# A change to a kernel

A Trainium2 kernel in raw Bass. Each change is traced through the code before it is run; then its result is given, and at the end why.

## The inputs

From the reference program:

~~~python
D_MODEL = 2048
BATCH = 1
SEQ = 512
DEPTH = 1
CHUNK = 64
D_MIX = D_MODEL
SB_HEADS = 8
SB_HEAD_DIM = 128
D_SB = SB_HEADS * SB_HEAD_DIM
POOL_WINDOWS = (2, 4, 8, 16)
POOL_GROUPS = len(POOL_WINDOWS)
D_POOL = D_MIX - D_SB
POOL_GROUP = D_POOL // POOL_GROUPS
D_IN = 4 * D_SB + 2 * D_POOL
Q_BLOCK = 128
EPS = 1e-6
kernel_name = "hybrid_stickbreak_pool_block"
_drawn_inputs = setup_inputs
def setup_inputs(seed: int = 0) -> dict:
    key = jax.random.key(seed)
    ks = jax.random.split(key, 8)
    x = jax.random.normal(ks[0], (BATCH, SEQ, D_MODEL), jnp.float32)
    pre_norm_gain = 1.0 + 0.05 * jax.random.normal(ks[1], (DEPTH, D_MODEL), jnp.float32)
    w_in = jax.random.normal(ks[2], (DEPTH, D_MODEL, D_IN), jnp.float32) * D_MODEL ** -0.5
    w_pool = jax.random.normal(ks[3], (DEPTH, POOL_GROUPS, POOL_GROUP, POOL_GROUP), jnp.float32) * POOL_GROUP ** -0.5
    pool_scale = 1.0 + 0.1 * jax.random.normal(ks[4], (DEPTH, D_POOL), jnp.float32)
    w_out = jax.random.normal(ks[5], (DEPTH, D_MIX, D_MODEL), jnp.float32) * D_MIX ** -0.5
    post_norm_gain = 1.0 + 0.05 * jax.random.normal(ks[6], (DEPTH, D_MODEL), jnp.float32)
    return {"x": x, "pre_norm_gain": pre_norm_gain, "w_in": w_in, "w_pool": w_pool,
            "pool_scale": pool_scale, "w_out": w_out, "post_norm_gain": post_norm_gain}
def setup_inputs(seed=0):
    import zlib
    import numpy as np
    out = dict(_drawn_inputs(seed))
    spreads = {}
    factors = {}
    for name, (base, spread) in spreads.items():
        noise = np.random.default_rng([zlib.crc32(name.encode()), seed]).standard_normal(out[name].shape)
        drawn = base * np.exp(spread * noise) if base else spread * noise
        out[name] = __import__('jax').numpy.asarray(drawn.astype(out[name].dtype))
    for name, factor in factors.items():
        out[name] = (out[name] * factor).astype(out[name].dtype)
    return out
~~~

## The kernel

This version passes the check below. Parts that the changes do not touch are left out, as marked.

~~~python
from contextlib import ExitStack
import concourse.bass as bass
from concourse import mybir
F32 = mybir.dt.float32
F32R = mybir.dt.float32r
ACT = mybir.ActivationFunctionType
ALU = mybir.AluOpType
AX_X = mybir.AxisListType.X
P = 128
BANK = 512
SEQ = 512
D = 2048
KT = D // P
HEADS = 8
HD = 128
D_SB = HEADS * HD
# ... lines 17 to 19 left out
TT = SEQ // P
CHUNK = 2048
KC = CHUNK // BANK
KK = KT // KC
PER_HEAD = 5
HEAD_CHUNKS = PER_HEAD * HEADS
OUT_CHUNKS = (D // BANK) * KK
SCALE = float(HD) ** -0.5
EPS = 1e-6
WIDTH = [SEQ - P * b for b in range(TT)]
# ... lines 30 to 35 stand in the diff
OPERAND = KH * SEQ
QUARTER = KH * P
UNITS = HEAD_CHUNKS // 2
UNIT_KINDS = PER_HEAD
LAST_UNIT = UNITS - 1
V_STEPS = KT
V_ORDER = [k + half for k in range(KH) for half in (0, KH)]
# ... lines 43 to 56 left out
PAIRS = KH // 2
# ... lines 58 to 63 left out
LATE_OF = {kind: t for t, kind in enumerate(LATE)}
LAST = LATE_OF[5, 0]
SPLIT_ORDER = list(range(LAST - PAIRS)) + [t for q in range(PAIRS) for t in (LAST - PAIRS + q, LAST + q)]
SPLIT_AT = {t: n for n, t in enumerate(SPLIT_ORDER)}
# ... lines 68 to 96 left out
def hybrid_layer(nc, xT, x, pre_gain, w_v, w_heads, w_pool, pool_scale, w_out, post_gain, out):
    with ExitStack() as ctx:
        def sb(name, shape, dt=F32, scope=ctx):
            return scope.enter_context(nc.sbuf_tensor(name, shape, dt))
        def sem(name):
            return ctx.enter_context(nc.semaphore(name))
        with ExitStack() as early:
            fill = sb("fill", [P, P], scope=early)
        with ExitStack() as early:
            sb("x_rows_pad", [P, 5 * OPERAND], scope=early)
            x_rows = sb("x_rows", [P, TT * D], scope=early)
        a_ops = sb("a_ops", [P, PRODUCTS * OPERAND], F32R)
        mix = sb("mix", [P, KT * SEQ])
        with ExitStack() as heads:
            raw = sb("raw", [P, RAW_SLOTS * QUARTER], scope=heads)
        with ExitStack() as heads:
            raw_lo = sb("raw_lo", [P, RAW_SLOTS * QUARTER], F32R, heads)
        sb("raw_kept", [P, RAW_SLOTS * QUARTER])
        with ExitStack() as outs:
            sb("w_hi_pad", [P, (HI_SLOTS - 1) * QUARTER], scope=outs)
            o_sum = [sb(f"o_sum{i}", [P, SEQ], scope=outs) for i in range(2)]
        w_hi = sb("w_hi", [P, HI_SLOTS * QUARTER], F32R)
        neg_tri = sb("neg_tri", [P, P], F32R)
        neg_ones = sb("neg_ones", [P, P], F32R)
# ... lines 121 to 135 left out
        with ExitStack() as values:
            x_hi = [sb(f"x_hi{i}", [P, SEQ], F32R, values) for i in range(X_SLOTS)]
            x_lo = [sb("x_lo0", [P, SEQ], F32R, values)]
            sum1 = sb("sum1", [P, SEQ], scope=values)
            sum2 = sb("sum2", [P, SEQ], scope=values)
            x_lo += [sb(f"x_lo{i}", [P, SEQ], F32R, values) for i in range(1, X_SLOTS)]
            rstd_rows = sb("rstd_rows", [P, SEQ], scope=values)
        with ExitStack() as outs:
            o_hi3 = sb("o_hi3", [P, CHUNK], F32R, outs)
            o_lo3 = sb("o_lo3", [P, CHUNK], F32R, outs)
        with ExitStack() as outs:
            post_gain_rows = sb("post_gain_rows", [P, D], scope=outs)
            with ExitStack() as more:
                raw_more = sb("raw_more", [P, 2 * QUARTER], scope=more)
            raw_more_lo = sb("raw_more_lo", [P, 2 * QUARTER], F32R, outs)
        with ExitStack() as heads:
            tri_lo = sb("tri_lo", [P, TRI_COLS], F32R, heads)
            tri_hi = sb("tri_hi", [P, TRI_COLS], F32R, heads)
        with ExitStack() as heads:
            tri = sb("tri", [P, TRI_COLS], scope=heads)
        with ExitStack() as heads:
            q_hi = sb("q_hi", [P, SEQ], F32R, heads)
            q_lo = sb("q_lo", [P, SEQ], F32R, heads)
            k_hi = sb("k_hi", [P, SEQ], F32R, heads)
            k_lo = sb("k_lo", [P, SEQ], F32R, heads)
            wp_lo = sb("wp_lo", [P, 2 * P], F32R, heads)
            wp_hi = sb("wp_hi", [P, 2 * P], F32R, heads)
        with ExitStack() as heads:
            sb("q_pad", [P, SEQ], scope=heads)
            q_raw = sb("q_raw", [P, SEQ], scope=heads)
            sb("k_pad", [P, SEQ], scope=heads)
            k_raw = sb("k_raw", [P, SEQ], scope=heads)
            wp_raw = sb("wp_raw", [P, 2 * P], scope=heads)
        sb("tri_kept", [P, 2 * TRI_COLS])
        v_hi = sb("v_hi", [P, SEQ], F32R)
        v_lo = sb("v_lo", [P, SEQ], F32R)
        with ExitStack() as heads:
            cumsum = sb("cumsum", [P, MAX_WINDOW + SEQ], scope=heads)
# ... lines 174 to 179 stand in the diff
        with ExitStack() as outs:
            raw_last_lo = sb("raw_last_lo", [P, QUARTER], F32R, outs)
        gate_work = sb("gate_work", [P, SEQ])
        with ExitStack() as heads:
            later_lo = sb("later_lo", [P, HALF], F32R, heads)
# ... lines 185 to 190 stand in the diff
            return ps[:, i * BANK:(i + 1) * BANK]
        scores = ps[:, 0:TRI_COLS]
        Y = 3
        ACC = 4
        POOL = 6
        V_BANK = ((ACC, ACC + 1, 2, 0), (1, Y, POOL, POOL + 1))
# ... lines 197 to 217 left out
        w_split = sem("w_split")
# ... lines 219 to 221 left out
        step_done = sem("step_done")
# ... lines 223 to 237 left out
        folded = sem("folded")
        qk_hi_done = sem("qk_hi_done")
        qk_ready = sem("qk_ready")
        scores_done = sem("scores_done")
        z_abs = sem("z_abs")
        z_exp = sem("z_exp")
        z_ln = sem("z_ln")
        softplus_done = sem("softplus_done")
# ... lines 246 to 251 stand in the diff
        v_hi_done = sem("v_hi_done")
        v_ready = sem("v_ready")
        wp_hi_done = sem("wp_hi_done")
        wp_ready = sem("wp_ready")
        logits_done = sem("logits_done")
        weights_exp = sem("weights_exp")
# ... lines 258 to 274 left out
        pool_done = sem("pool_done")
# ... lines 276 to 315 left out
        beside = ps[:, (ACC + 2) * BANK:(ACC + 2) * BANK + 1]
        last_tile = ps[:, (ACC + 1) * BANK:(ACC + 2) * BANK + 1]
        def rows_part(s, a, b):
            at = (KH + 2 * s) * SEQ + a if a < D // 2 else 2 * s * SEQ + a - D // 2
# ... lines 320 to 327 left out
        def late_raw(t, lo=False):
# ... lines 329 to 382 left out
        def unit_chunks(u):
            i, r = u // UNIT_KINDS, u % UNIT_KINDS
            h0, h1 = 2 * i, 2 * i + 1
# ... lines 386 to 391 left out
        def unit_tiles(u):
            i, r = u // UNIT_KINDS, u % UNIT_KINDS
            h0, h1 = 2 * i, 2 * i + 1
# ... lines 395 to 406 left out
        def _(sp):
# ... lines 408 to 416 left out
            def load_v(i):
                if i >= RAW_SLOTS:
                    sp.wait_ge(step_done, i - RAW_SLOTS + 1)
# ... lines 420 to 423 left out
            for g in range(2):
                sp.dma_start(raw[:, g * BANK:(g + 1) * BANK],
                             w_v[g * KK][:, 0:BANK]).then_inc(w0_loaded[g], 16)
# ... lines 427 to 480 left out
            for j in range(RAW_SLOTS):
                sp.wait_ge(step_done, step_of(LAST_UNIT, j) + 1)
# ... lines 483 to 512 left out
        def _(act):
            act.dma_start(pre_gain_col[:, :], pre_gain).then_inc(gain_loaded, 16)
            act.preload_act_table_set("natural_log_exp_and_others")
            def x_hi_of(i):
                k = V_ORDER[i]
                act.wait_ge(x_loaded[i], 16)
                if i >= X_SLOTS:
                    act.wait_ge(step_done, i - X_SLOTS + 1)
                act.activation(x_hi[i % X_SLOTS][:, :], mix_tile(k), ACT.Copy,
                               scale=pre_gain_col[:, k:k + 1]).then_inc(x_hi_done, 1)
            def w_hi_of(g):
# ... lines 524 to 535 left out
                if g >= HI_SLOTS:
                    act.wait_ge(step_done, g - HI_SLOTS + 1)
                act.activation(hi_slot(g), raw_slot(raw, slot), ACT.Copy).then_inc(w_hi_done, 1)
# ... lines 539 to 542 left out
            def pairs(t, q, half, tok):
# ... lines 544 to 552 left out
            def a_hi_of(q, op):
                dst = operand(0, op, q)
                if op in (A11, A12, A22):
                    act.wait_ge(hn_done, 4 * (q + 1))
                    half, tok = {A11: (0, 0), A12: (1, 0), A22: (1, 1)}[op]
                    act.activation(dst, pairs(mix, q, half, tok), ACT.Copy).then_inc(a_hi_done, 1)
                    return
                act.wait_ge(a_summed, 4 * q + (R1, S2, S3, S4).index(op) + 1)
                if op == S3:
                    act.activation(dst, pairs(mix, q, 0, 1), ACT.Copy).then_inc(a_hi_done, 1)
                else:
                    act.activation(dst, split3((sum2 if op == S2 else sum1)[:, :]),
                                   ACT.Copy).then_inc(a_hi_done, 1)
            def v_drain(g, s):
                if (s, g) == (TT - 1, 1):
                    act.wait_ge(step_done, V_STEPS)
# ... lines 569 to 571 left out
                dst = mix[:, g * KC * SEQ:(g + 1) * KC * SEQ].rearrange(
# ... lines 573 to 578 left out
            act.activation(w_hi[:, 0:BANK], raw[:, 0:BANK], ACT.Copy).then_inc(w0_hi_done, 1)
            act.wait_ge(w0_loaded[1], 16)
            act.activation(w_hi[:, BANK:2 * BANK], raw[:, BANK:2 * BANK], ACT.Copy).then_inc(w_hi_done, 1)
# ... lines 582 to 592 left out
            for i in range(2, V_STEPS):
                if i == 2:
                    act.wait_ge(rstd_turned, 1)
                    for to in (2, 3):
                        for q in range(QUADRANTS):
                            act.activation(rstd_part(to, q), turned_part(q), ACT.Copy).then_inc(rstd_spread, 1)
# ... lines 599 to 617 left out
            def copy_out(u, p):
                act.wait_ge(step_done, step_of(u, p) + 1)
                src = product_bank(step_of(u, p))
                r, h = u % UNIT_KINDS, u // UNIT_KINDS * 2 + u % UNIT_KINDS // 2 - 1
                if p == 0:
                    if r in (2, 4):
                        act.wait_ge(v_ready, h + 1)
                    act.activation(p0_copy(u), src, ACT.Copy).then_inc(copied, 1)
                elif p == 1:
                    if u > 0:
                        act.wait_ge(folded, 3 * u)
                    act.activation(p1_neg[:, :], src, ACT.Copy, scale=-1.0).then_inc(copied, 1)
                elif p == 2:
                    if r in (2, 4):
                        act.wait_ge(u_mixed, h + 1)
                    act.activation(p2_copy(u), src, ACT.Copy, scale=-1.0).then_inc(copied, 1)
                else:
                    act.wait_ge(folded, 3 * u + 3)
                    act.activation(unit_tiles(u)[0][:, HALF:SEQ], src[:, HALF:SEQ],
                                   ACT.Copy).then_inc(copied, 1)
            def k_hi_of(h, u):
                act.wait_ge(folded, 3 * u + 2)
                act.activation(k_hi[:, :], k_raw[:, :], ACT.Copy).then_inc(qk_hi_done, 1)
            def q_hi_of(h, u):
                act.wait_ge(combined, 4 * u + 4)
                act.activation(q_hi[:, :], q_raw[:, :], ACT.Copy, scale=SCALE).then_inc(qk_hi_done, 1)
            def softplus_exp(h):
                act.wait_ge(scores_done, h + 1)
                act.activation(tri[:, :], scores, ACT.Abs).then_inc(z_abs, 1)
                act.wait_ge(z_abs, h + 1)
                act.activation(tri[:, :], tri[:, :], ACT.Exp, scale=-1.0).then_inc(z_exp, 1)
            def softplus_ln(h):
                act.wait_ge(z_exp, h + 1)
                act.activation(tri[:, :], tri[:, :], ACT.Ln, bias=1.0).then_inc(z_ln, 1)
            def softplus_hi_of(h):
                act.wait_ge(softplus_masked, 2 * h + 2)
# ... lines 654 to 664 stand in the diff
            def weights_hi_of(h):
                act.wait_ge(weights_masked, 2 * h + 2)
                act.activation(tri_hi[:, :], tri[:, :], ACT.Copy).then_inc(weights_hi, 1)
            def v_hi_of(h):
                if h == 0:
                    act.wait_ge(v_drained, 2 * TT)
                else:
                    act.wait_ge(y_done, h)
                act.activation(v_hi[:, :], mix_tile(h), ACT.Copy).then_inc(v_hi_done, 1)
            def gate_softplus(h, which):
# ... lines 675 to 678 left out
                else:
                    act.wait_ge(folded, 3 * u + 2)
                if n:
                    act.wait_ge(gate_done, n)
                src = mix_tile(h if which else HEADS + h)
# ... lines 684 to 692 left out
            def mixed_hi_of(z):
                act.wait_ge(u_mixed, z + 1)
                act.activation(mixed_hi[:, :], work[:, :], ACT.Copy).then_inc(mixed_hi_done, 1)
            def wp_hi_of(z):
                act.wait_ge(wp_loaded, 16 * (z + 1))
                act.activation(wp_hi[:, :], wp_raw[:, :], ACT.Copy).then_inc(wp_hi_done, 1)
            def mix_hi_of(k):
                act.wait_ge(step_done, step_of(LAST_UNIT, k // 4) + 1)
                if k < HEADS:
                    act.wait_ge(y_free, k + 1)
                else:
                    act.wait_ge(pool_free, k - HEADS + 1)
                act.activation(mix_part(k, 0), mix_tile(k), ACT.Copy).then_inc(mix_hi_done, 1)
            def o_hi_of(n):
                if n < OUT_SLOTS - 1:
                    act.wait_ge(step_done, step_of(LAST_UNIT, 4 + n) + 1)
                elif n == OUT_SLOTS - 1:
                    act.wait_ge(y_done, HEADS)
                else:
                    act.wait_ge(o_chunk_done, n - OUT_SLOTS + 1)
                for b in range(2):
                    j = 2 * n + b
                    act.wait_ge(raw_loaded[half_slot(j)], TURN["half", j])
                    act.activation(out_weights(0, n % OUT_SLOTS)[:, b * QUARTER:(b + 1) * QUARTER],
                                   raw_slot(raw, half_slot(j)), ACT.Copy).then_inc(o_hi_done, 1)
            for u in range(UNITS):
                i, r = u // UNIT_KINDS, u % UNIT_KINDS
# ... lines 720 to 726 stand in the diff
                    if 0 < step_of(u, p) - V_STEPS < STEPS - V_STEPS - 2:
                        w_hi_of(step_of(u, p) + 2)
                    if u == 0 and p in (1, 3, 4):
                        for s in {1: (2, 3), 3: (0, 1), 4: (2, 3)}[p]:
                            v_drain(int(p > 1), s)
                    if r == 0:
                        if i > 0:
# ... lines 734 to 739 stand in the diff
                                gate_softplus(h0 - 1, 1)
                            if p == 5:
                                gate_sigmoid(h0 - 1, 1)
                        if p == 4:
                            v_hi_of(h0)
                        if p == 6:
                            k_hi_of(h0, u)
                    if r == 1:
                        if p == 0:
                            q_hi_of(h0, u - 1)
                        if p == 2:
                            softplus_exp(h0)
# ... lines 752 to 757 stand in the diff
                    if r == 2:
                        if p == 1:
                            weights_exp_of(h0)
                        if p == 2:
                            weights_hi_of(h0)
                        if p == 3:
                            mixed_hi_of(2 * i)
                        if p == 5:
                            v_hi_of(h1)
                        if p == 6:
                            gate_softplus(h0, 0)
                    if r == 3:
# ... lines 770 to 777 left out
                        if p == 6:
                            k_hi_of(h1, u)
                    if r == 4:
                        if p == 0:
                            q_hi_of(h1, u - 1)
                        if p == 2:
                            softplus_exp(h1)
                        if p == 3:
                            softplus_ln(h1)
                            wp_hi_of(2 * i + 1)
# ... lines 788 to 793 stand in the diff
                            if last:
                                o_hi_of(1)
                            gate_softplus(h1, 0)
                    if last:
                        if p == 1:
                            mix_hi_of(0)
# ... lines 800 to 806 left out
            h = HEADS - 1
            copy_out(LAST_UNIT, 6)
# ... lines 809 to 821 left out
            def s_hi_of(q, op):
# ... lines 823 to 829 left out
                act.activation(s_operand(0, op, q), src, ACT.Copy).then_inc(s_hi_done, 1)
            def s3_hi_of(q):
                act.wait_ge(late_done, PAIRS)
                act.wait_ge(s_summed, 3 * q + 3)
                act.activation(s3_operand(0, q), mix_pair(q, 0, 1), ACT.Copy).then_inc(s3_hi_done, 1)
            def late_hi_of(t):
# ... lines 836 to 844 left out
                if t < HI_SLOTS:
                    act.wait_ge(step_done, STEPS)
# ... lines 847 to 852 left out
                act.activation(late_hi(t), late_raw(t), ACT.Copy).then_inc(late_hi_done, 1)
# ... lines 854 to 884 left out
            def keep_of(p, i):
# ... lines 886 to 890 left out
                if p == 0:
                    act.activation(rows_tile_of(i, 3), form_bank(0, i), ACT.Copy).then_inc(kept, 1)
# ... lines 893 to 926 left out
        def _(dve):
# ... lines 928 to 936 left out
            def x_lo_of(i):
                k = V_ORDER[i]
                dve.wait_ge(x_hi_done, i + 1)
                dve.scalar_tensor_tensor(x_lo[i % X_SLOTS][:, :], mix_tile(k), pre_gain_col[:, k:k + 1],
                                         x_hi[i % X_SLOTS][:, :].bitcast(F32),
                                         ALU.mult, ALU.subtract).then_inc(x_split, 1)
            def w_lo_of(g):
                dve.wait_ge(w_hi_done, g + 1)
                slot = step_slot(g)
                dve.tensor_tensor(raw_slot(raw_lo, slot), raw_slot(raw, slot), hi_slot(g).bitcast(F32),
                                  ALU.subtract).then_inc(w_split, 1)
            def w_sum(u, p):
                if p == 2:
                    dve.wait_ge(step_done, step_of(u - 1, 5) + 1 if u else 15)
# ... lines 951 to 953 left out
                else:
                    dve.wait_ge(step_done, step_of(u - 1, 6) + 1 if u else 16)
# ... lines 956 to 958 left out
                dve.tensor_tensor(raw_slot(raw, ROLE[u][p]), raw_slot(raw, ROLE[u][a]),
                                  raw_slot(raw, ROLE[u][b]), ALU.add).then_inc(w_summed, 1)
            def pairs(t, q, half, tok):
# ... lines 962 to 970 left out
            def hn_of(q):
# ... lines 972 to 979 left out
                dve.tensor_tensor(split3(sum1[:, :]), pairs(mix, q, 1, 1), pairs(mix, q, 0, 1),
                                  ALU.subtract).then_inc(a_summed, 1)
            def a_sums(q):
                dve.wait_ge(a_summed, 4 * q + 1)
                dve.scalar_tensor_tensor(split3(sum2[:, :]), split3(sum1[:, :]), -1.0,
                                         pairs(mix, q, 0, 0), ALU.mult,
                                         ALU.subtract).then_inc(a_summed, 1)
                a21 = pairs(mix, q, 0, 1)
                dve.tensor_tensor(a21, pairs(mix, q, 0, 0), a21, ALU.subtract).then_inc(a_summed, 1)
            def a_sum4(q):
                dve.wait_ge(a_split, PRODUCTS * q + R1 + 1)
                dve.wait_ge(a_summed, 4 * q + 2)
                dve.scalar_tensor_tensor(split3(sum1[:, :]), pairs(mix, q, 1, 0), -1.0,
                                         split3(sum2[:, :]), ALU.mult,
                                         ALU.subtract).then_inc(a_summed, 1)
            def a_lo_of(q, op):
                dve.wait_ge(a_hi_done, PRODUCTS * q + op + 1)
                hi, lo = operand(0, op, q).bitcast(F32), operand(1, op, q)
                if op in (A11, A12, A22, S3):
                    half, tok = {A11: (0, 0), A12: (1, 0), A22: (1, 1), S3: (0, 1)}[op]
                    dve.tensor_tensor(lo, pairs(mix, q, half, tok), hi, ALU.subtract).then_inc(a_split, 1)
                else:
                    dve.tensor_tensor(lo, split3((sum2 if op == S2 else sum1)[:, :]), hi,
                                      ALU.subtract).then_inc(a_split, 1)
# ... lines 1004 to 1006 left out
            dve.tensor_tensor(raw_lo[:, 0:BANK], raw[:, 0:BANK], w_hi[:, 0:BANK].bitcast(F32),
                              ALU.subtract).then_inc(w0_split, 1)
            dve.wait_ge(w_hi_done, 1)
            dve.tensor_tensor(raw_lo[:, BANK:2 * BANK], raw[:, BANK:2 * BANK],
                              w_hi[:, BANK:2 * BANK].bitcast(F32), ALU.subtract).then_inc(w_split, 1)
# ... lines 1012 to 1025 left out
            dve.tensor_scalar(ms_col[:, :], ss_col[:, :], 1.0 / D, EPS, ALU.mult,
                              ALU.add).then_inc(ms_ready, 1)
# ... lines 1028 to 1062 left out
            def fold_c22(u):
                n2 = unit_tiles(u)[1]
                dve.wait_ge(combined, 4 * u + 2)
                dve.wait_ge(folded, 3 * u + 1)
                dve.tensor_tensor(n2[:, HALF:SEQ], p1_neg[:, 0:HALF], p1_neg[:, HALF:SEQ],
                                  ALU.add).then_inc(folded, 1)
            def combine(u, p):
                n1, n2 = unit_tiles(u)
                r, h = u % UNIT_KINDS, u // UNIT_KINDS * 2 + u % UNIT_KINDS // 2 - 1
                dve.wait_ge(step_done, step_of(u, p) + 1)
                src = product_bank(step_of(u, p))
                if p == 3:
# ... lines 1075 to 1079 left out
                    dve.tensor_tensor(n2, p2_copy(u), src, ALU.subtract).then_inc(combined, 1)
                    dve.wait_ge(combined, 4 * u + 1)
                    dve.tensor_tensor(n2[:, 0:HALF], n2[:, 0:HALF], n2[:, HALF:SEQ],
                                      ALU.add).then_inc(folded, 1)
                elif p == 4:
                    dve.tensor_tensor(p1_neg[:, :], p1_neg[:, :], src, ALU.subtract).then_inc(combined, 1)
                    if u < LAST_UNIT:
                        fold_c22(u)
                elif p == 5:
                    kept = p0_copy(u)
                    dve.tensor_tensor(kept, kept, src, ALU.add).then_inc(combined, 1)
# ... lines 1091 to 1093 left out
                    dve.tensor_tensor(n1[:, 0:HALF], kept[:, 0:HALF], kept[:, HALF:SEQ],
                                      ALU.add).then_inc(folded, 1)
                else:
                    dve.wait_ge(copied, 4 * u + 4)
                    dve.tensor_tensor(n1[:, HALF:SEQ], src[:, 0:HALF], n1[:, HALF:SEQ],
                                      ALU.add).then_inc(combined, 1)
            def k_lo_of(h):
                dve.wait_ge(qk_hi_done, 2 * h + 1)
                dve.tensor_tensor(k_lo[:, :], k_raw[:, :], k_hi[:, :].bitcast(F32),
                                  ALU.subtract).then_inc(qk_ready, 1)
            def q_lo_of(h):
                dve.wait_ge(qk_hi_done, 2 * h + 2)
                dve.scalar_tensor_tensor(q_lo[:, :], q_raw[:, :], SCALE, q_hi[:, :].bitcast(F32),
                                         ALU.mult, ALU.subtract).then_inc(qk_ready, 1)
            def softplus_of(h):
                dve.wait_ge(z_ln, h + 1)
                dve.scalar_tensor_tensor(tri[:, :], scores, 0.0, tri[:, :],
                                         ALU.max, ALU.add).then_inc(softplus_done, 1)
            def later_sum_of(h, u):
                if h == HEADS - 1:
# ... lines 1114 to 1133 stand in the diff
                                  ALU.subtract).then_inc(weights_ready, 1)
            def v_lo_of(h):
                dve.wait_ge(v_hi_done, h + 1)
                dve.tensor_tensor(v_lo[:, :], mix_tile(h), v_hi[:, :].bitcast(F32),
                                  ALU.subtract).then_inc(v_ready, 1)
            def y_of(h):
# ... lines 1140 to 1142 left out
            def gate_logsig_of(h, which):
                dve.wait_ge(gate_ln, 2 * h + which + 1)
                src = mix_tile(h if which else HEADS + h)
                dve.scalar_tensor_tensor(gate_work[:, :], src, 0.0, gate_work[:, :],
                                         ALU.min, ALU.subtract).then_inc(gate_logsig, 1)
            def gate_of(h, which):
                dve.wait_ge(gate_sig, 2 * h + which + 1)
                tile = mix_tile(h if which else HEADS + h)
                dve.tensor_tensor(tile, tile, gate_work[:, :], ALU.mult).then_inc(gate_done, 1)
            def u_window_of(z):
                u = z // 2 * UNIT_KINDS + 1
# ... lines 1154 to 1159 stand in the diff
                    dve.wait_ge(vec_const, VEC + 2 + GROUPS)
                dve.tensor_tensor_scan(cumsum[:, MAX_WINDOW:], ones_col[:, 0:1].to_broadcast([P, SEQ]),
                                       src, 0.0, ALU.mult, ALU.add).then_inc(u_summed, 1)
                lagged = MAX_WINDOW - WINDOWS[z // 2]
                dve.wait_ge(u_summed, z + 1)
                dve.tensor_tensor(work[:, :], cumsum[:, MAX_WINDOW:], cumsum[:, lagged:lagged + SEQ],
                                  ALU.subtract).then_inc(u_window, 1)
            def u_mixed_of(z):
# ... lines 1168 to 1173 left out
                dve.scalar_tensor_tensor(work[:, :], work[:, :], 1.0 / WINDOWS[i], mix_tile(HEADS + z),
                                         ALU.mult, ALU.subtract).then_inc(u_mixed, 1)
            def mixed_lo_of(z):
                dve.wait_ge(mixed_hi_done, z + 1)
                dve.tensor_tensor(mixed_lo[:, :], work[:, :], mixed_hi[:, :].bitcast(F32),
                                  ALU.subtract).then_inc(mixed_ready, 1)
            def wp_lo_of(z):
                dve.wait_ge(wp_hi_done, z + 1)
                dve.tensor_tensor(wp_lo[:, :], wp_raw[:, :], wp_hi[:, :].bitcast(F32),
                                  ALU.subtract).then_inc(wp_ready, 1)
            def pool_of(i, t):
                rows = mix_tile(HEADS + 2 * i + t)
                if i == 0 and t == 0:
                    dve.wait_ge(scale_loaded, 16)
                dve.wait_ge(pool_done, 2 * i + 2)
# ... lines 1189 to 1191 left out
            def mix_lo_of(k):
                dve.wait_ge(mix_hi_done, MIX_ORDER.index(k) + 1)
                dve.tensor_tensor(mix_part(k, 1), mix_tile(k), mix_part(k, 0).bitcast(F32),
                                  ALU.subtract).then_inc(mix_split, 1)
            def o_lo_of(n):
                for b in range(2):
# ... lines 1198 to 1200 left out
                    dve.tensor_tensor(out_weights(1, n % OUT_SLOTS)[:, cols],
                                      raw_slot(raw, half_slot(j)),
                                      out_weights(0, n % OUT_SLOTS)[:, cols].bitcast(F32),
                                      ALU.subtract).then_inc(o_split, 1)
            for u in range(UNITS):
                i, r = u // UNIT_KINDS, u % UNIT_KINDS
                h0, h1 = 2 * i, 2 * i + 1
# ... lines 1208 to 1317 left out
            def s_sums(q):
                if q == 0:
                    dve.wait_ge(y_free, HEADS)
                    dve.wait_ge(pool_free, 2 * GROUPS)
                    dve.wait_ge(mix_split, KT)
                    dve.wait_ge(step_done, STEPS)
# ... lines 1324 to 1326 left out
                dve.tensor_tensor(sum_pair(o_sum[0]), mix_pair(q, 1, 1), a21,
                                  ALU.subtract).then_inc(s_summed, 1)
                dve.wait_ge(s_summed, 3 * q + 1)
                dve.scalar_tensor_tensor(sum_pair(o_sum[1]), sum_pair(o_sum[0]), -1.0, a11,
                                         ALU.mult, ALU.subtract).then_inc(s_summed, 1)
                dve.tensor_tensor(a21, a11, a21, ALU.subtract).then_inc(s_summed, 1)
            def s4_sums(q):
                t = sum_pair(o_sum[q % 2])
                dve.wait_ge(s_split, 2 * PAIRS + max(q - 1, 0))
                dve.tensor_tensor(t, mix_pair(q, 1, 1), mix_pair(q, 1, 0), ALU.subtract).then_inc(s_summed, 1)
                dve.wait_ge(s_summed, 3 * PAIRS + 2 * q + 1)
                dve.tensor_tensor(t, t, mix_pair(q, 0, 1), ALU.add).then_inc(s_summed, 1)
            def s_lo_of(q, op):
                dve.wait_ge(s_hi_done, 2 * PAIRS + q + 1 if op == 3 else 2 * q + op)
                src = o_sum[q % 2] if op == 3 else o_sum[op - 1]
                dve.tensor_tensor(s_operand(1, op, q), sum_pair(src), s_operand(0, op, q).bitcast(F32),
                                  ALU.subtract).then_inc(s_split, 1)
# ... lines 1344 to 1359 left out
            def rows_gain(s, dc):
                gain = post_gain_rows[:, dc * BANK:(dc + 1) * BANK]
                dst = rows_tile_of(s, dc)
# ... lines 1363 to 1448 left out
            def row_final(s):
# ... lines 1450 to 1453 left out
                for a, b in FINAL:
# ... lines 1455 to 1462 left out
                    dve.scalar_tensor_tensor(rows, rows, out_rstd[:, s:s + 1], residual,
                                             ALU.mult, ALU.add).then_inc(final_done, 1)
# ... lines 1465 to 1468 left out
            for n, s in enumerate(TAIL_ROWS):
                dve.tensor_reduce(out_ms[:, s:s + 1], out_ss[:, 4 * s:4 * s + 3], AX_X,
                                  ALU.add).then_inc(out_summed, 1)
                dve.wait_ge(out_summed, 2 + 2 * n + 1)
                dve.tensor_scalar(out_ms[:, s:s + 1], out_ms[:, s:s + 1], D * EPS, None,
                                  ALU.add).then_inc(out_summed, 1)
# ... lines 1475 to 1488 left out
        def _(pool):
# ... lines 1490 to 1493 left out
            pool.tensor_copy(neg_ones[:, :], fill[:, :]).then_inc(pool_const, 1)
# ... lines 1495 to 1505 left out
            def add_b(u, p, done):
# ... lines 1507 to 1511 left out
                pool.dma_start(raw_slot(raw, slot), w_heads[unit_chunks(u)[1]][:, a:a + QUARTER],
                               accum_op=ALU.add).then_inc(done, 16)
# ... lines 1514 to 1529 left out
            pool.wait_ge(weights_exp, HEADS)
            mask(weights_masked)
            def add_late(p, q):
                t = LATE_OF[p, q]
                pool.wait_ge(raw_loaded[late_slot(t)], TURN["late", t])
                pool.dma_start(late_raw(t), out_weights_of(3, q if p == 1 else PAIRS + q),
                               accum_op=ALU.add).then_inc((late_t1 if p == 1 else late_t3)[q], 16)
# ... lines 1537 to 1555 left out
        def _(pe):
# ... lines 1557 to 1562 left out
            def values_step(i):
                slot = i % RAW_SLOTS
                hi, lo = hi_slot(i), raw_slot(raw_lo, slot)
                xh, xl = x_hi[i % X_SLOTS], x_lo[i % X_SLOTS]
                if i == 0:
                    for g in range(2):
                        pe.wait_ge(*((w0_hi_done, 1) if g == 0 else (w_hi_done, 1)))
                        pe.wait_ge(x_hi_done, 1)
                        for s in range(TT):
                            pe.matmul(bank(V_BANK[g][s]), xh[:, s * P:(s + 1) * P],
                                      hi[:, g * BANK:(g + 1) * BANK], start=True, stop=False,
                                      skip_group_check=True)
                    pe.wait_ge(x_split, 1)
                    for g in range(2):
                        pe.wait_ge(*((w0_split, 1) if g == 0 else (w_split, 1)))
                        for s in range(TT):
                            cols = slice(g * BANK, (g + 1) * BANK)
                            pe.matmul(bank(V_BANK[g][s]), xh[:, s * P:(s + 1) * P], lo[:, cols],
                                      start=False, stop=False, skip_group_check=True)
                            mm = pe.matmul(bank(V_BANK[g][s]), xl[:, s * P:(s + 1) * P], hi[:, cols],
                                           start=False, stop=False, skip_group_check=True)
                    mm.then_inc(step_done, 1)
                    return
                if i < V_STEPS - 1:
                    def one(s, g, x, w):
                        return pe.matmul(bank(V_BANK[g][s]), x[:, s * P:(s + 1) * P],
                                         w[:, g * BANK:(g + 1) * BANK], start=False, stop=False,
                                         skip_group_check=True)
                    pe.wait_ge(x_hi_done, i + 1)
                    pe.wait_ge(w_hi_done, i + 1)
                    for s in range(TT):
                        for g in range(2):
                            one(s, g, xh, hi)
                    pe.wait_ge(x_split, i + 1)
                    for s in range(TT):
                        for g in range(2):
                            one(s, g, xl, hi)
                    pe.wait_ge(w_split, i + 1)
                    for s in range(TT):
                        for g in range(2):
                            mm = one(s, g, xh, lo)
                    mm.then_inc(step_done, 1)
                    return
                pe.wait_ge(x_split, i + 1)
                pe.wait_ge(w_split, i + 1)
                for s in range(TT):
                    for g in range(2):
                        mm = three(bank(V_BANK[g][s]), both((xh, xl), s * P, (s + 1) * P),
                                   both((hi, lo), g * BANK, (g + 1) * BANK), False, True)
                        if (s, g) != (TT - 1, 1):
                            mm.then_inc(v_rows_done, 1)
                mm.then_inc(step_done, 1)
            pe.wait_ge(pool_const, POOL_CONSTS)
            for _ in range(WARM):
                pe.matmul(bank(V_BANK[1][TT - 1]).rearrange("p (a b) -> p a b", a=TT), neg_tri[:, :],
                          neg_ones[:, :].unsqueeze(1).to_broadcast([P, TT, P]), start=True, stop=True,
                          skip_group_check=True)
            for i in range(V_STEPS):
                values_step(i)
            def product(u, p):
# ... lines 1623 to 1627 left out
                        pe.wait_ge(v_drained, p + 1)
                if p in (0, 1) and u:
                    pe.wait_ge(combined, 4 * u + p - 1)
                if p in (2, 3, 4):
                    pe.wait_ge(copied, 4 * u + p - 1)
                if p in (5, 6):
# ... lines 1634 to 1649 stand in the diff
                if h == 0:
                    pe.wait_ge(v_drained, 2 * TT)
                pe.wait_ge(qk_ready, 2 * h + 2)
                for b in range(TT):
                    a, z = tri_part(b)
                    mm = three(ps[:, a:z], both((k_hi, k_lo), b * P, (b + 1) * P),
                               both((q_hi, q_lo), b * P, SEQ), b < 3, False)
                mm.then_inc(scores_done, 1)
            def suffix_sums(h):
# ... lines 1659 to 1686 stand in the diff
                if h:
                    pe.wait_ge(y_free, h)
                for b in range(TT):
                    a, z = tri_part(b)
                    mm = three(bank(Y)[:, b * P:], both((v_hi, v_lo), b * P, (b + 1) * P),
                               both((tri_hi, tri_lo), a, z), b == 0, b == TT - 1)
                mm.then_inc(y_done, 1)
            def pool_tiles(z):
# ... lines 1695 to 1698 left out
                for t in range(2):
                    mm = three(bank(POOL + t), both((wp_hi, wp_lo), t * P, (t + 1) * P),
                               both((mixed_hi, mixed_lo), 0, SEQ), z % 2 == 0, z % 2 == 1)
                mm.then_inc(pool_done, 1)
            for u in range(UNITS):
                i, r = u // UNIT_KINDS, u % UNIT_KINDS
                h0, h1 = 2 * i, 2 * i + 1
                for p in range(PRODUCTS):
# ... lines 1707 to 1721 left out
                    if r == 4:
                        if p == 1:
                            qk(h1)
                        if p == 4:
                            pool_tiles(2 * i + 1)
            def rows_tile(dc, s, c):
                slot = (KK * dc + c) % OUT_SLOTS
                hi, lo = out_weights(0, slot), out_weights(1, slot)
                for k in range(KC):
                    tile = OUT_KK[c] * KC + k
                    mm = three(rows_bank(dc, s), both((mix_part(tile, 0), mix_part(tile, 1)), s * P, (s + 1) * P),
                               both((hi, lo), k * BANK, (k + 1) * BANK),
                               c == 0 and k == 0, c == KK - 1 and k == KC - 1)
                return mm
# ... lines 1736 to 1741 left out
            suffix_sums(HEADS - 1)
# ... lines 1743 to 1748 left out
            weighted_values(HEADS - 1)
# ... lines 1750 to 1754 left out
            for c in range(2, KK):
                pe.wait_ge(o_split, 2 * (c + 1))
                mix_needed(c)
                for s in range(TT):
                    mm = rows_tile(0, s, c)
                    if c == KK - 1 and s < TT - 1:
                        mm.then_inc(rows_done, 1)
                mm.then_inc(o_chunk_done, 1)
# ... lines 1763 to 1765 left out
            def plain_step(t):
                q = LATE[t][1]
                pe.wait_ge(late_split, t + 1)
                for s in range(TT):
                    if t == 0 and s == Y:
                        pe.wait_ge(y_free, HEADS)
                    for k in range(2):
                        tile = 2 * q + k
                        mm = three(rows_bank(1, s),
                                   both((mix_part(tile, 0), mix_part(tile, 1)), s * P, (s + 1) * P),
                                   late_weights(t, k), t == 0 and k == 0, t == FORM - 1 and k == 1)
                    if t == FORM - 1 and s < TT - 1:
                        mm.then_inc(rows_done, 1)
                mm.then_inc(late_done, 1)
# ... lines 1780 to 1786 left out
            def form_tile(t, i):
                p, q = LATE[t]
                for k in range(2):
                    mm = three(form_bank(p, i), form_operand(p, 2 * q + k, i), late_weights(t, k),
# ... lines 1791 to 1819 left out
            for i in range(2):
                for t in range(LAST, LATE_STEPS):
                    if i == 0:
                        pe.wait_ge(late_split, SPLIT_AT[t] + 1)
                    mm = form_tile(t, i)
                mm.then_inc(c11_done, 1)
def kernel(x, pre_norm_gain, w_in, w_pool, pool_scale, w_out, post_norm_gain):
# ... lines 1827 to 1837 left out
    heads = parts[:, [0, 1, 3, 4, 5]].reshape(HEAD_CHUNKS, P, CHUNK)
# ... lines 1839 to 1857 left out
~~~

## The check

Each version is built for the chip and then run in the instruction-level simulator with its race detector on. The run must end, and the outputs must be finite and agree with the reference within bounds. A version can fail by a data race, a semaphore race, a deadlock, NaN or inf, wrong values, a read of memory that it has not written, or a refusal by the build. The simulator fills memory that was never written with NaN and refuses most reads of bytes that still belong to an earlier tile.

## Change 1, to the kernel above

~~~diff
--- before.py
+++ after.py
@@ -30,6 +30,7 @@
 START = [0, BANK, 2 * BANK, BANK + WIDTH[1]]
 TRI_COLS = sum(WIDTH)
 PRODUCTS = 7
+RESTS_FIRST = (2, 4, 6)
 A11, R1, S2, S4, S3, A12, A22 = range(PRODUCTS)
 HALF = SEQ // 2
 KH = KT // 2
@@ -174,6 +175,8 @@
             work = sb("work", [P, SEQ], scope=heads)
         sb("cumsum_pad", [P, MAX_WINDOW])
         mixed_hi = sb("mixed_hi", [P, SEQ], F32R)
+        with ExitStack() as heads:
+            first_sum = sb("first_sum", [P, WIDTH[1]], scope=heads)
         mixed_lo = sb("mixed_lo", [P, SEQ], F32R)
         with ExitStack() as outs:
             raw_last = sb("raw_last", [P, QUARTER], scope=outs)
@@ -185,6 +188,8 @@
             later_hi = sb("later_hi", [P, HALF], F32R, heads)
         with ExitStack() as heads:
             later_sum = sb("later_sum", [P, HALF], scope=heads)
+        later = {1: (later_sum[:, :], later_hi[:, :], later_lo[:, :]),
+                 0: (first_sum[:, :], mixed_hi[:, 0:WIDTH[1]], mixed_lo[:, 0:WIDTH[1]])}
         p1_neg = sb("p1_neg", [P, SEQ])
         ps = ctx.enter_context(nc.psum_tensor("ps", [P, 8 * BANK], F32))
         def bank(i):
@@ -246,6 +251,7 @@
         softplus_masked = sem("softplus_masked")
         softplus_hi = sem("softplus_hi")
         softplus_ready = sem("softplus_ready")
+        later_copied = sem("later_copied")
         later_summed = sem("later_summed")
         later_hi_done = sem("later_hi_done")
         later_ready = sem("later_ready")
@@ -654,11 +660,24 @@
                 if h % 2 == 1:
                     act.wait_ge(pool_done, h + 1)
                 act.activation(tri_hi[:, :], tri[:, :], ACT.Copy).then_inc(softplus_hi, 1)
+            def later_copy_of(h, u):
+                if h == HEADS - 1:
+                    return
+                act.wait_ge(softplus_masked, 2 * h + 2)
+                if h:
+                    act.wait_ge(pool_done, h + h % 2)
+                act.activation(later[0][0][:, 0:P], tri[:, START[1]:START[1] + P],
+                               ACT.Copy).then_inc(later_copied, 1)
+                act.wait_ge(folded, 3 * u + 2)
+                act.activation(later[1][0][:, 0:P], tri[:, START[2]:START[2] + P],
+                               ACT.Copy).then_inc(later_copied, 1)
             def later_hi_of(h):
                 if h == HEADS - 1:
                     return
-                act.wait_ge(later_summed, 2 * h + 2)
-                act.activation(later_hi[:, :], later_sum[:, :], ACT.Copy).then_inc(later_hi_done, 1)
+                act.wait_ge(later_copied, 2 * h + 2)
+                for n, b in enumerate((1, 0)):
+                    act.wait_ge(later_summed, 2 * h + n + 1)
+                    act.activation(later[b][1], later[b][0], ACT.Copy).then_inc(later_hi_done, 1)
             def weights_exp_of(h):
                 act.wait_ge(logits_done, h + 1)
                 act.activation(tri[:, :], scores, ACT.Exp).then_inc(weights_exp, 1)
@@ -720,7 +739,7 @@
                 h0, h1 = 2 * i, 2 * i + 1
                 last = u == LAST_UNIT
                 for p in range(PRODUCTS):
-                    if p in (1, 2, 3):
+                    if p in (1, 2, 3) and not (p == 1 and r == 0 and i > 0):
                         copy_out(u, p - 1)
                     if p == 0 and u > 0:
                         copy_out(u - 1, 6)
@@ -734,6 +753,7 @@
                             if p == 1:
                                 gate_sigmoid(h0 - 1, 0)
                                 weights_exp_of(h0 - 1)
+                                copy_out(u, 0)
                             if p == 2:
                                 weights_hi_of(h0 - 1)
                             if p == 3:
@@ -752,6 +772,7 @@
                         if p == 3:
                             softplus_ln(h0)
                         if p == 5:
+                            later_copy_of(h0, u)
                             softplus_hi_of(h0)
                         if p == 6:
                             later_hi_of(h0)
@@ -788,6 +809,7 @@
                         if p == 5:
                             if last:
                                 o_hi_of(0)
+                            later_copy_of(h1, u)
                             softplus_hi_of(h1)
                         if p == 6:
                             later_hi_of(h1)
@@ -1114,20 +1136,25 @@
                     return
                 dve.wait_ge(folded, 3 * u + 2)
                 dve.wait_ge(softplus_masked, 2 * h + 2)
-                dve.tensor_tensor(later_sum[:, :], tri[:, START[1] + P:START[1] + WIDTH[1]],
-                                  tri[:, START[2]:START[2] + WIDTH[2]], ALU.add).then_inc(later_summed, 1)
+                second, first = later[1][0], later[0][0]
+                dve.tensor_tensor(second[:, P:], tri[:, START[2] + P:START[2] + WIDTH[2]],
+                                  tri[:, START[3]:START[3] + P], ALU.add).then_inc(later_summed, 1)
+                if h:
+                    dve.wait_ge(pool_done, h + h % 2)
+                dve.wait_ge(later_copied, 2 * h + 2)
                 dve.wait_ge(later_summed, 2 * h + 1)
-                dve.tensor_tensor(later_sum[:, P:HALF], later_sum[:, P:HALF],
-                                  tri[:, START[3]:START[3] + P], ALU.add).then_inc(later_summed, 1)
+                dve.tensor_tensor(first[:, P:], tri[:, START[1] + P:START[1] + WIDTH[1]], second,
+                                  ALU.add).then_inc(later_summed, 1)
             def softplus_lo_of(h):
                 dve.wait_ge(softplus_hi, h + 1)
                 dve.tensor_tensor(tri_lo[:, :], tri[:, :], tri_hi[:, :].bitcast(F32),
                                   ALU.subtract).then_inc(softplus_ready, 1)
                 if h == HEADS - 1:
                     return
-                dve.wait_ge(later_hi_done, h + 1)
-                dve.tensor_tensor(later_lo[:, :], later_sum[:, :], later_hi[:, :].bitcast(F32),
-                                  ALU.subtract).then_inc(later_ready, 1)
+                for n, b in enumerate((1, 0)):
+                    dve.wait_ge(later_hi_done, 2 * h + n + 1)
+                    dve.tensor_tensor(later[b][2], later[b][0], later[b][1].bitcast(F32),
+                                      ALU.subtract).then_inc(later_ready, 1)
             def weights_lo_of(h):
                 dve.wait_ge(weights_hi, h + 1)
                 dve.tensor_tensor(tri_lo[:, :], tri[:, :], tri_hi[:, :].bitcast(F32),
@@ -1154,6 +1181,8 @@
                 src = mix_tile(HEADS + z)
                 dve.wait_ge(combined, 4 * u + 4)
                 dve.wait_ge(folded, 3 * u + 3)
+                if z % 2 == 0:
+                    dve.wait_ge(logits_done, z + 1)
                 if z:
                     dve.wait_ge(pool_done, z)
                 else:
@@ -1634,16 +1663,27 @@
                     pe.wait_ge(combined, 4 * u + p - 4)
                 hi, lo = hi_slot(g), raw_slot(raw_lo, ROLE[u][p])
                 dst = product_bank(g)
-                for k in range(KH):
-                    a = p * OPERAND + k * SEQ
-                    pe.matmul(dst, hi[:, k * P:(k + 1) * P], a_ops[:, a:a + SEQ],
-                              start=k == 0 and p in (0, 1, 5), stop=False, skip_group_check=True)
-                pe.wait_ge(w_split, g + 1)
-                for k in range(KH):
-                    a = p * OPERAND + k * SEQ
-                    mm = pe.matmul(dst[:, HALF:SEQ], lo[:, k * P:(k + 1) * P], a_ops[:, a:a + HALF],
-                                   start=False, stop=k == KH - 1, skip_group_check=True)
-                mm.then_inc(step_done, 1)
+                def rounded(stop):
+                    for k in range(KH):
+                        a = p * OPERAND + k * SEQ
+                        mm = pe.matmul(dst, hi[:, k * P:(k + 1) * P], a_ops[:, a:a + SEQ],
+                                       start=k == 0 and p in (0, 1, 5), stop=stop and k == KH - 1,
+                                       skip_group_check=True)
+                    return mm
+                def rests(stop):
+                    for k in range(KH):
+                        a = p * OPERAND + k * SEQ
+                        mm = pe.matmul(dst[:, HALF:SEQ], lo[:, k * P:(k + 1) * P], a_ops[:, a:a + HALF],
+                                       start=False, stop=stop and k == KH - 1, skip_group_check=True)
+                    return mm
+                if p in RESTS_FIRST:
+                    pe.wait_ge(w_split, g + 1)
+                    rests(False)
+                    rounded(True).then_inc(step_done, 1)
+                else:
+                    rounded(False)
+                    pe.wait_ge(w_split, g + 1)
+                    rests(True).then_inc(step_done, 1)
             def tri_part(b, skip=0):
                 return START[b] + skip * P, START[b] + WIDTH[b]
             def qk(h):
@@ -1659,28 +1699,26 @@
                 pe.wait_ge(softplus_ready, h + 1)
                 if h == 0:
                     pe.wait_ge(pool_const, POOL_CONSTS)
-                for b in range(TT):
-                    for later in range(b, TT if b or h == HEADS - 1 else 1):
-                        a, z = tri_part(b, later - b)
-                        src, end = tri_part(later)
-                        sta = neg_tri if later == b else neg_ones
-                        pe.matmul(ps[:, a:z], sta[:, :], tri_hi[:, src:end], start=False,
-                                  stop=False, skip_group_check=True)
-                        mm = pe.matmul(ps[:, a:z], sta[:, :], tri_lo[:, src:end], start=False,
-                                       stop=later == TT - 1, skip_group_check=True)
+                def sums(sta, a, z, hi, lo):
+                    pe.matmul(ps[:, a:z], sta[:, :], hi, start=False, stop=False, skip_group_check=True)
+                    return pe.matmul(ps[:, a:z], sta[:, :], lo, start=False, stop=True,
+                                     skip_group_check=True)
+                for a, z in ((0, BANK), (BANK, 2 * BANK), tri_part(2)):
+                    sums(neg_tri, a, z, tri_hi[:, a:z], tri_lo[:, a:z])
                 if h == HEADS - 1:
-                    mm.then_inc(logits_done, 1)
-                    return
-                src = START[1]
-                pe.matmul(ps[:, P:2 * P], neg_ones[:, :], tri_hi[:, src:src + P], start=False,
-                          stop=False, skip_group_check=True)
-                pe.matmul(ps[:, P:2 * P], neg_ones[:, :], tri_lo[:, src:src + P], start=False,
-                          stop=True, skip_group_check=True)
-                pe.wait_ge(later_ready, h + 1)
-                pe.matmul(ps[:, 2 * P:SEQ], neg_ones[:, :], later_hi[:, :], start=False,
-                          stop=False, skip_group_check=True)
-                pe.matmul(ps[:, 2 * P:SEQ], neg_ones[:, :], later_lo[:, :], start=False,
-                          stop=True, skip_group_check=True).then_inc(logits_done, 1)
+                    pairs = [(b, n) for b in (0, 1, 2) for n in range(b + 1, TT)]
+                else:
+                    pairs = [(2, 3)]
+                for b, n in pairs:
+                    a, z = tri_part(b, n - b)
+                    src, end = tri_part(n)
+                    mm = sums(neg_ones, a, z, tri_hi[:, src:end], tri_lo[:, src:end])
+                if h < HEADS - 1:
+                    for n, b in enumerate((1, 0)):
+                        a, z = tri_part(b, 1)
+                        pe.wait_ge(later_ready, 2 * h + n + 1)
+                        mm = sums(neg_ones, a, z, later[b][1], later[b][2])
+                mm.then_inc(logits_done, 1)
             def weighted_values(h):
                 pe.wait_ge(weights_ready, h + 1)
                 pe.wait_ge(v_ready, h + 1)
~~~

### Trace

1. Hunks in order.
 - `RESTS_FIRST = (2, 4, 6)` is a new constant.
 - `first_sum`, [P, 384] F32, is declared in its own scope between `mixed_hi` and `mixed_lo`.
 - The dict `later` maps 1 to `later_sum/later_hi/later_lo` and 0 to `first_sum/mixed_hi/mixed_lo`, 384 columns.
 - Semaphore `later_copied` is new.
 - ACT gains `later_copy_of`. `later_hi_of` now makes two increments per head.
 - On ACT, `copy_out(u, 0)` for r = 0, i > 0 moves behind `weights_exp_of`.
 - `later_copy_of` is called at p = 5 of r = 1 and r = 4.
 - DVE `later_sum_of` and `softplus_lo_of` are rewritten. `u_window_of` gains a wait on `logits_done`.
 - PE `product` may run the rests first. `suffix_sums` is regrouped.

2. Where does `first_sum` lie? Take the base of `cumsum` as X. That scope holds `cumsum` of MAX_WINDOW + 512 columns and then `work`. After it closes, `cumsum_pad` takes MAX_WINDOW, `mixed_hi` lies on `cumsum[:, MAX_WINDOW:]`, and `mixed_lo` lies on `work`. The scope of `first_sum` closes before `mixed_lo` is declared, so `first_sum` covers `mixed_lo[:, 0:384]`. Since that scope closes first, no later address moves. So each write of `first_sum` or `later[0]` must be ordered against `cumsum`, `work`, `mixed_hi` and `mixed_lo`.

3. Is the aliased low part sound? DVE computes `later[0][2] = later[0][0] - later[0][1]` with output and first input at equal addresses and equal steps, element on element. ACT's read of `first_sum` ends before it, by `dve.wait_ge(later_hi_done, 2 * h + n + 1)`, n = 1. `later_lo` and `later_sum` share their place in the same manner inside `p1_neg[:, 0:256]`; `later_hi` is `p1_neg[:, 256:512]`.

4. Does a new write land on pool operands still being read? ACT and DVE both wait for `pool_done, h + h % 2`.
 - h = 1: 2, so `pool_tiles(0)` and `(1)` have ended. PE issues `pool_tiles(1)` at r = 4, p = 4, before ACT's p = 5.
 - h = 2: 2, all earlier ones.
 - h = 5: 6.
 - h = 6: 6.
 - h = 0: no pool product exists, and z = 0 is windowed only after unit 1 completes. The overlapping `values` tiles belong to the work before unit 1's products.
 The write of `mixed_hi` by `later_hi_of` follows `later_summed`, 2h+2, which DVE raises after the same wait. Closed.

5. The opposite direction: can a window overwrite the sums before PE reads them? For z = 0, 2, 4, 6 the added `dve.wait_ge(logits_done, z + 1)` precedes the scan into `cumsum`. `logits_done` comes on the last matmul, which reads `later[0]`. For z = 1, `pool_done` 1 implies z = 0 was windowed, hence logits of head 0. Head 1's sums are read in the next r = 0, and z = 2 waits for logits 3, which includes head 1. Ordered.

6. Could that wait deadlock? PE's `suffix_sums(h0)` needs `later_ready` 2h+2 from `softplus_lo_of(h0)` on DVE. ACT supplies its inputs at r = 1, p = 5 and 6. `u_window_of(2i)` can run only after unit r = 1 ends (`combined, 4 * u + 4`), and ACT uses its result at r = 2, p = 3, two trips after `weights_exp_of(h0)` at p = 1. The DVE and PE calls, lines 1208 to 1317 and 1707 to 1721, are left out. No printed line puts the window before `softplus_lo_of`, yet this place stays unproved.

7. `p1_neg` against `later[1]`: ACT waits `folded, 3 * u + 2` before copying 128 columns into `later_sum`, and DVE waits for it too. That value is raised by `fold_c22(u)`, the last reader of `p1_neg`. It exists for every u < 19; unit 19 serves head 7, which returns early. The next writer is `copy_out(u+1, 1)` at p = 2, behind `weights_exp_of` at p = 1, which waits for logits. ACT is strict FIFO, so that start is late enough. Can ACT's new wait at p = 5 block? Product 4 needs `copied` 4u+3, issued by ACT at p = 3, so `fold_c22` can come.

8. `tri` is aliased by `tri_lo`, which `softplus_lo_of` writes. ACT's two copies read `tri` after `softplus_masked` 2h+2 and before `softplus_hi` on its queue. DVE waits for `softplus_hi` h+1, and `later_sum_of` waits for `later_copied` 2h+2. Both cover the read.

9. Counts, head 0: `later_copied` 2; `later_summed` 1 and 2; `later_hi_done` 1 and 2; `later_ready` 1 and 2. Head 3: 8; 7 and 8; 7 and 8; 7 and 8. Head 6: 14; 13 and 14 for the rest. Waits use 2h+n+1. The old `later_ready, h + 1` and `later_hi_done, h + 1` are gone from the printed code. Each semaphore has one incrementing engine.

10. The arithmetic. START = [0, 512, 1024, 896]. `second` = tri[1024:1152], then tri[1152:1280] + tri[896:1024]. `first` = tri[512:640], then tri[640:896] + `second`, 256 wide each. That add reads `second[:, 0:P]` from ACT (waited by `later_copied`) and `second[:, P:]` from DVE (waited by `later_summed, 2h+1`). PE adds `later[1]` to 640:896 and `later[0]` to 128:512. Tile 0's columns get blocks 1 to 3 and tile 1's get 2 and 3, as before. The pair (2, 3) gives 1152:1280 from 896:1024.

11. Diagonals: (0, 512), (512, 1024) and (1024, 1280) take `neg_tri`. The middle one holds blocks 1 and 3, both diagonal, in one bank. Head 7's six pairs have widths 384, 256, 128, 256, 128, 128 with matching sources. No output crosses a bank, all are `start=False` onto the scores, and F32R operands are written as F32R.

12. Rests first: p = 2, 4, 6 never have `start`, which is only for 0, 1, 5. So no bit clear follows the rests, and adding into `dst[:, HALF:SEQ]` in either order gives the same sum. The bank waits stand before both. `w_split` g+1 follows `w_hi_done` g+1, and nothing PE would signal lies between, so waiting earlier closes no cycle. `step_done` sits on the last matmul in both forms, and matmuls complete in order, as the Trainium skill's TensorE page states.

13. The moved `copy_out(u, 0)` for u = 5, 10, 15: `copied` keeps its order 4u+1, 4u+2. PE's product 2 waits for 4u+1, which now follows `logits_done` of head h0-1. `suffix_sums` must therefore precede product 2 on PE. The old order already required it before product 3. ACT runs one trip behind PE (`qk` at p = 1, `softplus_exp` at p = 2), which puts it at p = 0 or thereabouts. Lines 1707 to 1721 are left out. The move also keeps the copy off any region the suffix sums still read; `p0_copy` itself is not printed.

14. Weighing. No printed line yields a race, a wrong sum or an unwritten read. The riskiest new access is the `first_sum`/`mixed_hi` overlay of `cumsum` and `work`, closed by the `pool_done` waits one way and `dve.wait_ge(logits_done, z + 1)` the other. What remains is a deadlock through the unseen call order, or an alias of `p0_copy`. The forecast is a pass.

Verdict before the run: it passes the check (chance of passing: 80 in 100).

### Result

The version passed the check. It also gave the right result on a Trainium2 chip.

## Why change 1 passed

A near version failed with a data race:

~~~text
RaceCondition: Single-core race (core 0)
WRITE(first_sum) without proper synchronization with prior op READ(mixed_lo) which is PE instruction #981, but this WRITE is only synchronized with PE instructions through #976.
Prior Instruction I-5036 :  PE Matmult out=[dt.float32@ps_set+3584:[[4096, 128], [1, 512]]] in=[dt.float32r@mixed_lo_set:[[512, 128], [1, 512]], dt.float32r@wp_hi_set+128:[[256, 128], [1, 128]]] start_tensor_calc=False stop_tensor_calc=False tile_size=(128, 128) tile_position=(0, 0) 
[cut]
~~~

From that version to this one:

~~~diff
--- before.py
+++ after.py
@@ -666,5 +666,5 @@
                 act.wait_ge(softplus_masked, 2 * h + 2)
                 if h:
-                    act.wait_ge(pool_done, h)
+                    act.wait_ge(pool_done, h + h % 2)
                 act.activation(later[0][0][:, 0:P], tri[:, START[1]:START[1] + P],
                                ACT.Copy).then_inc(later_copied, 1)
@@ -1141,5 +1141,5 @@
                                   tri[:, START[3]:START[3] + P], ALU.add).then_inc(later_summed, 1)
                 if h:
-                    dve.wait_ge(pool_done, h)
+                    dve.wait_ge(pool_done, h + h % 2)
                 dve.wait_ge(later_copied, 2 * h + 2)
                 dve.wait_ge(later_summed, 2 * h + 1)
~~~

It could most easily have broken at the new overlay. `first_sum` shares bytes with `mixed_lo`, which `pool_tiles` still reads. PE issues `pool_tiles(2 * i + 1)` at r = 4, p = 4, and ACT calls `later_copy_of(h1, u)` at p = 5, with no order between the engines but a semaphore.

For odd `h`, `pool_done, h + h % 2` asks for h + 1. Head 1 waits for 2, so `pool_tiles(1)` has ended. For even `h` it stays h, which already covers all earlier pool products: head 2 waits for 2.

The near version had `pool_done, h`, so head 1 waited only for `pool_tiles(0)`. Its message names WRITE(first_sum) against PE instruction #981 reading `mixed_lo`, with PE synchronised only through #976. The output offset 3584 = 7 × 512 is bank `POOL + 1`, with `wp_hi` at 128, hence t = 1. The value of z is not named; likely it is an odd one. The old wait in `softplus_hi_of`, `pool_done, h + 1`, comes after the copy on ACT and so cannot guard it.

In the kernel before the change no `first_sum` existed. The deciding rule, that a cross-engine overwrite needs a wait covering the last reader, comes from the message and agrees with the Trainium skill's account of independent engines.

The trace in hindsight. Step 4 decided it: it worked out `pool_done` as 2, 2, 6, 6 for heads 1, 2, 5, 6 and placed `pool_tiles(1)` before ACT's p = 5. Step 5 closed the reverse direction with `logits_done, z + 1`. 

Step 6 rested on the left-out DVE and PE calls, and step 13 on the left-out PE calls and `p0_copy`; "at p = 0 or thereabouts" was a guess. Step 4's remark on the `values` tiles also cited no ordering line. The simulator pass settles the deadlock doubt and the alias doubt under the checker; the chip run gave the right result.

To carry over. When a new buffer is laid over operands another engine still reads, work out the guarding wait's value for odd and even indices, and check that it covers the last reader issued before the write, not merely one earlier product.
